# A change to a kernel

A Trainium2 kernel in raw Bass. Each change is traced through the code before it is run; then its result is given, and at the end why.

## The inputs

From the reference program:

~~~python
D_MODEL = 1024
BATCH = 1
SEQ = 512
DEPTH = 2
EPS = 1e-6
GRID_W = 64
POOL_WINDOWS = (2, 4, 8, 16)
N_POOL_GROUPS = 4
POOL_GROUP_DIM = D_MODEL // 8
POOL_DIM = N_POOL_GROUPS * POOL_GROUP_DIM
ATT_HEADS = 8
ATT_KV_HEADS = 2
ATT_HEAD_DIM = D_MODEL // 16
ATT_Q_DIM = ATT_HEADS * ATT_HEAD_DIM
ATT_KV_DIM = ATT_KV_HEADS * ATT_HEAD_DIM
Q_BLOCK = 128
ROPE_THETA = 10000.0
EVEN_IN_DIM = POOL_DIM + ATT_Q_DIM + 2 * ATT_KV_DIM
EVEN_MIX_DIM = POOL_DIM + ATT_Q_DIM
MLSTM_HEADS = 8
MLSTM_QK_DIM = D_MODEL // 16
MLSTM_V_DIM = D_MODEL // 8
MLSTM_QK_WIDTH = MLSTM_HEADS * MLSTM_QK_DIM
MLSTM_V_WIDTH = MLSTM_HEADS * MLSTM_V_DIM
N_GATES = 4 * MLSTM_HEADS
ODD_IN_DIM = 2 * MLSTM_QK_WIDTH + 2 * MLSTM_V_WIDTH + N_GATES
CONV_K = 5
CHUNK = 128
FFN_HIDDEN = -(-8 * D_MODEL // (3 * 256)) * 256
DEPTH_2 = 1
CHUNK_2 = 64
N_MEM = 256
MEM_HEADS = 4
MEM_HEAD_DIM = D_MODEL // MEM_HEADS
MIX_WIDTH = D_MODEL
HG_WIDTH = MIX_WIDTH // 2
HG_HEADS = 4
SB_HEADS = 8
SB_BLOCK = 128
def setup_inputs(seed=0):
    out = dict(first_inputs(seed))
    for name, value in second_inputs(seed + 1).items():
        if name != "x":
            out[name + "_2"] = value
    return out
def setup_inputs(seed=0):
    import zlib
    import numpy as np
    out = dict(_drawn_inputs(seed))
    spreads = {}
    factors = {'ev_b_pool': 4.911,
     'ev_q_gain': 8.0,
     'ev_k_gain': 8.0,
     'od_conv_b': 8.0,
     'ffn1_norm_2': 8.0,
     'mix_norm_2': 4.08,
     'hg_gnorm_2': 8.0,
     'sb_gnorm_2': 45.242,
     'mem_q_norm_2': 8.0,
     'mem_kv_norm_2': 8.0,
     'ffn2_norm_2': 25.141}
    for name, (base, spread) in spreads.items():
        noise = np.random.default_rng([zlib.crc32(name.encode()), seed]).standard_normal(out[name].shape)
        drawn = base * np.exp(spread * noise) if base else spread * noise
        out[name] = __import__('jax').numpy.asarray(drawn.astype(out[name].dtype))
    for name, factor in factors.items():
        out[name] = (out[name] * factor).astype(out[name].dtype)
    return out
~~~

## The kernel

This version passes the check below. Parts that the changes do not touch are left out, as marked.

~~~python
from contextlib import ExitStack, contextmanager
import numpy as np
import concourse.bass as bass
from concourse import mybir
ALU = mybir.AluOpType
ACT = mybir.ActivationFunctionType
AX = mybir.AxisListType
F32 = mybir.dt.float32
F32R = mybir.dt.float32r
I32 = mybir.dt.int32
P = 128
D = 1024
S = 512
KC = D // P
TB = S // P
FF = 2816
FB = FF // P
N_MEM = 256
# ... lines 19 to 64 left out
    def link(self, ins):
        self.add(ins)
        self.settle()
def program(nc, xT, memT, stream, params, tables, even_tables, mix_tables, w_pool, outT):
    ctx = ExitStack()
    with ctx:
# ... lines 71 to 107 left out
        bank = ctx.enter_context(nc.psum_tensor("bank", [P, 8, 512], F32))
        def col(name, i=0):
            return par[:, PCOL[name] + i:PCOL[name] + i + 1]
# ... lines 111 to 157 left out
        def split_next_hi(act, m, i=0):
            if m + 2 < n_units:
                split_hi(act, m + 2, i)
        def split_next_lo(dve, m, i=0):
            if m + 2 < n_units:
                split_lo(dve, m + 2, i)
# ... lines 164 to 224 left out
            def scalar(self, act, st):
                act.wait_ge(par_loaded, 16)
                nc.scalar.activation(cond[:, :], par[:, PCOL["c"]:PCOL["c"] + KC], ACT.Silu).then_inc(self.silu_done, 1)
                for k in range(KC):
                    self.norm.square(act, k)
                self.norm.take_root(act)
                split_hi(act, 0)
# ... lines 232 to 256 left out
            def vector(self, dve, st):
                dve.wait_ge(par_loaded, 16)
                dve.wait_ge(self.silu_done, 1)
                for n in range(KC - 1):
                    self.add_unit(dve, n)
                    if n == KC - 3:
                        self.norm.take_inverse(dve)
                self.add_unit(dve, KC - 1)
                split_lo(dve, 0)
                self.write_mod(dve, st, 0)
# ... lines 267 to 345 left out
            def high(self, act, k):
                act.wait_ge(scaled, self.c0 + k + 1)
                nc.scalar.activation(h_hi[:, k, :], self.t[:, k, :], ACT.Identity,
                                     bias=self.shift(k)).then_inc(h_hi_done, 1)
            def low(self, dve, k):
                dve.wait_ge(h_hi_done, KC * self.n + k + 1)
                nc.vector.scalar_tensor_tensor(h_lo[:, k, :], self.t[:, k, :], self.shift(k), h_hi[:, k, :],
                                               ALU.add, ALU.subtract).then_inc(h_ready, 1)
# ... lines 354 to 374 left out
            def scalar(self, act, st):
                if not self.begun:
                    self.take_root(act)
                if self.final:
                    return
                for k in range(KC):
                    self.high(act, k)
                    if k == 2 and self.begun:
                        split_hi(act, 1)
                    if k == 2 and self.late is not None:
                        split_next_hi(act, self.late)
# ... lines 386 to 433 left out
            def low(self, dve, k):
                dve.wait_ge(h_hi_done, KC * self.n + k + 1)
                nc.vector.scalar_tensor_tensor(h_lo[:, k, :], x[:, k, :], self.scale(k), h_hi[:, k, :], ALU.mult,
                                               ALU.subtract).then_inc(h_ready, 1)
            def scalar(self, act, st):
                if not self.early:
                    act.wait_ge(unit_used, self.late + 1)
                    for k in range(KC):
                        self.gain(act, k)
                    for k in range(KC - 2, KC):
                        self.square(act, k)
                split_next_hi(act, self.late)
                self.take_root(act)
                act.wait_ge(row_done, self.n + 1)
                nc.scalar.activation(inv_rows[:, :], bank[:, self.ROW, :], ACT.Copy).then_inc(self.rows_done, 1)
            def vector(self, dve, st):
                if self.early:
                    self.low(dve, KC - 1)
                else:
                    for k in range(KC):
                        self.low(dve, k)
                for k in range(1 if self.early else KC - 2, KC):
                    self.add_square(dve, k)
                self.take_inverse(dve)
                split_next_lo(dve, self.late)
# ... lines 459 to 483 left out
            def scalar(self, act, st):
                for u in range(4):
                    if self.during:
                        self.during.prepare_scalar(act, u)
                    if u < 3:
                        split_next_hi(act, self.m0 + u)
                    if not (self.after.deferred and u == 3):
                        for b in range(2):
                            self.after.square(act, 2 * u + b)
                if self.after.late is None:
                    split_next_hi(act, self.last_unit)
# ... lines 495 to 705 left out
        class ToFeatures:
# ... lines 707 to 723 left out
            def group_squares(self, act, st, g):
                self.ready(act, g)
                if g:
                    act.wait_ge(self.sq, g)
                for t in range(TB):
                    c = t * self.groups + g
                    ins = nc.scalar.activation(self.junk[:, 0:self.group],
                                               self.rows[:, t, g * self.group:(g + 1) * self.group], ACT.Square,
                                               accum_out=self.sums[:, c:c + 1])
                    if t < TB - 1:
                        st.link(ins)
                    else:
                        ins.then_inc(self.sq, 1)
            def take_roots(self, act):
                act.wait_ge(self.sq, self.groups)
                four = 4.0 if self.gate_tanh else 1.0
                nc.scalar.activation(self.roots, self.sums, ACT.Sqrt, bias=col("eps4") if self.gate_tanh else eps,
                                     scale=four / self.group).then_inc(self.root, 1)
            def gate_rows(self, dve, b):
                dve.wait_ge(self.sq, self.per_chunk * (b + 1))
# ... lines 744 to 750 left out
            def take_inverses(self, dve, st):
                dve.wait_ge(self.root, 1)
                st.link(nc.vector.reciprocal(self.inv, self.roots))
            def scale_rows(self, dve, b):
                if self.gate is not None:
                    dve.wait_ge(self.gated, b + 1)
                for a in range(self.per_chunk):
                    g = self.per_chunk * b + a
                    c = slice(g * self.group, (g + 1) * self.group)
                    inv = self.inv.rearrange("p (t g) -> p t g", t=TB)[:, :, g:g + 1]
                    nc.vector.tensor_tensor(self.rows[:, :, c], self.rows[:, :, c],
                                            inv.to_broadcast([P, TB, self.group]), ALU.mult).then_inc(
                                                self.rows_ready, 1)
            def high(self, act, b):
                act.wait_ge(self.turned, b + 1)
                out, src = h_hi[:, self.first + b, :], bank[:, self.banks[b % 2], :]
                if self.gain:
                    ins = nc.scalar.activation(out, src, ACT.Identity, bias=0.0, scale=self.gain(b))
                else:
                    ins = nc.scalar.activation(out, src, ACT.Copy)
                ins.then_inc(self.hi, 1)
            def low(self, dve, b):
                dve.wait_ge(self.hi, b + 1)
                out, src, hi = (h_lo[:, self.first + b, :], bank[:, self.banks[b % 2], :],
                                h_hi[:, self.first + b, :])
                if self.gain:
                    ins = nc.vector.scalar_tensor_tensor(out, src, self.gain(b), hi, ALU.mult, ALU.subtract)
                else:
                    ins = nc.vector.tensor_tensor(out, src, hi, ALU.subtract)
                ins.then_inc(self.lo, 1)
# ... lines 781 to 791 left out
            def scalar(self, act, st):
                if self.group:
                    self.take_roots(act)
                for b in range(self.n):
                    self.high(act, b)
            def vector(self, dve, st):
                if self.group:
                    self.take_inverses(dve, st)
                    for b in range(2):
                        self.scale_rows(dve, b)
                for b in range(self.n):
                    if self.group and b + 2 < self.n:
                        self.scale_rows(dve, b + 2)
                    self.low(dve, b)
# ... lines 806 to 814 left out
        class Softmax:
# ... lines 816 to 856 left out
            def vector(self, dve, st):
                for s in range(self.n + 2):
                    if s < self.n:
                        dve.wait_ge(self.scored, s + 1)
                        st.link(nc.vector.tensor_reduce(self.mx[:, s:s + 1], bank[:, 4 + s % 2, 0:self.keys], AX.X,
                                                        ALU.max))
                        nc.vector.tensor_scalar(self.nm[:, s:s + 1], self.mx[:, s:s + 1], -self.scale, None,
                                                ALU.mult).then_inc(self.max_done, 1)
                    t = s - 2
                    if t >= 0:
                        dve.wait_ge(self.p_done, t + 1)
                        nc.vector.reciprocal(self.rc[:, t:t + 1], self.rs[:, t:t + 1]).then_inc(self.inverted, 1)
                    if s < self.n and self.beside:
                        self.beside.vector_step(dve, st, s)
            def scalar(self, act, st):
                for s in range(self.n + 4):
                    if s < self.n:
# ... lines 874 to 876 left out
                        nc.scalar.activation(self.p[:, s % 4, :], bank[:, 4 + s % 2, 0:self.keys], ACT.Exp,
                                             bias=self.nm[:, s:s + 1], scale=self.scale,
# ... lines 879 to 889 left out
                    if t >= 0:
                        act.wait_ge(self.summed, t + 1)
                        act.wait_ge(self.inverted, t + 1)
                        nc.scalar.activation(self.out(t), bank[:, t % 2, 0:self.n_out], ACT.Copy,
                                             scale=self.rc[:, t:t + 1]).then_inc(self.out_done, 1)
        class Even:
            PAD = 8
            W = S + 2 * PAD
            STEPS = 4 * TB
            u = area(0, 4, W)
            sums = area(4 * W, 2, W)
# ... lines 901 to 905 left out
            qn, sq, t = area(16992, 5, S), area(19552, 2, S), area(20576, 2, S)
# ... lines 907 to 910 left out
            mx, nm, rs, rc, q_root, q_inv, q_scale = (small[:, 32 * a:32 * a + 32] for a in range(7))
# ... lines 912 to 932 left out
            def gpsimd(self, pool):
                st = Steps(pool, sem("pool_steps"))
                pool.wait_ge(unit_used, self.m0 + 1)
# ... lines 936 to 956 left out
            def scalar(self, act, st):
                m = self.m0
                act.wait_ge(unit_used, m + 1)
                nc.scalar.activation(self.sq[:, 0, :], bank[:, 0, :], ACT.Square).then_inc(self.kv_read, 1)
# ... lines 961 to 964 left out
                nc.scalar.activation(self.k_root, bank[:, 4, 0:2 * TB], ACT.Sqrt, bias=eps, scale=1.0 / 64).then_inc(
# ... lines 966 to 969 left out
                for u in (1, 2):
# ... lines 971 to 979 left out
                    for r in range(2):
                        nc.scalar.activation(self.qn[:, 2 * u - 2 + r, :], bank[:, 2 * slot(m + u) + r, :], ACT.Copy,
                                             scale=col("q_gain")).then_inc(self.q_gained, 1)
                    split_next_hi(act, m + u)
                act.wait_ge(self.q_summed, 4)
                nc.scalar.activation(self.q_root, bank[:, 5, 0:32], ACT.Sqrt, bias=eps, scale=1.0 / 64).then_inc(
                    self.q_rooted, 1)
                self.copy_u(act, 0)
                for s in range(self.STEPS + 4):
# ... lines 989 to 994 left out
                    if s < self.STEPS:
# ... lines 996 to 998 left out
                        for h in range(2):
                            c = 2 * s + h
                            nc.scalar.activation(self.p[s % 4][:, h, :], bank[:, 4 + 2 * (s % 2) + h, :], ACT.Exp,
                                                 bias=self.nm[:, c:c + 1], scale=self.q_scale[:, c:c + 1],
# ... lines 1003 to 1016 left out
            def copy_u(self, act, g):
                if g % 2:
                    act.wait_ge(unit_used, self.m0 + 4 + g // 2)
# ... lines 1020 to 1023 left out
            def vector(self, dve, st):
# ... lines 1025 to 1029 left out
                nc.vector.reciprocal(self.k_inv, self.k_root).then_inc(self.k_normed, 1)
# ... lines 1031 to 1046 left out
                for s in range(self.STEPS + 6):
# ... lines 1048 to 1068 left out
                    if s - 1 in self.POOL_STEP:
                        g = self.POOL_STEP.index(s - 1)
                        dve.wait_ge(self.pool_mm, g + 1)
                        nc.vector.tensor_scalar(self.pooled[:, g, :], bank[:, 1, :], col("b_pool", g),
                                                col("pool_scale", g), ALU.add, ALU.mult).then_inc(self.pool_out, 1)
# ... lines 1074 to 1106 left out
            def half(self, pe, u, r):
# ... lines 1108 to 1130 left out
            def tensor(self, pe):
# ... lines 1132 to 1138 left out
                self.sum_pairs(pe, bank[:, 4, :], self.sq[:, 0, :]).then_inc(self.k_summed, 1)
# ... lines 1140 to 1154 left out
                for b in range(2):
                    pe.wait_ge(self.q_squared, b + 1)
                    self.sum_pairs(pe, bank[:, 5, 8 * b:8 * b + 8], self.sq[:, b, :]).then_inc(self.q_summed, 1)
# ... lines 1158 to 1161 left out
                for b in range(2, 4):
                    pe.wait_ge(self.q_squared, b + 1)
                    self.sum_pairs(pe, bank[:, 5, 8 * b:8 * b + 8], self.sq[:, b - 2, :]).then_inc(self.q_summed, 1)
# ... lines 1165 to 1224 left out
        class Mlstm:
            R, H, PAD, REFS = 40, 8, 4, TB - 1
            N = P + 1
# ... lines 1228 to 1233 left out
            gates, fb, ab, lf, f, g, em, ex, ln = (area(16448 + a * S, S) for a in range(9))
# ... lines 1235 to 1238 left out
            qs = [area(a, 2, 3 * P) for a in (3328, 16960, 17728, 16960)]
# ... lines 1240 to 1244 left out
            PIECES = [[(0, 0), (1, 0), (1, 1), (2, 0), (2, 1), (2, 2)], [(0, 1), (0, 2), (0, 3), (1, 2), (1, 3), (2, 3)]]
            def __init__(self, norm):
                self.norm, self.m0 = norm, FIRST_UNIT["odd_in"]
                (self.s_evac, self.s_pe_prep, self.s_dve_prep, self.s_act_prep, self.s_conv, self.s_silu, self.s_keys,
                 self.s_copied, self.s_moved, self.s_landed0, self.s_landed1, self.s_scored, self.s_masked,
                 self.s_weights, self.s_se, self.s_summed, self.s_out) = (
                    sem("mlstm_" + n) for n in ("evac", "pe_prepared", "dve_prepared", "act_prepared", "conv", "silu",
                                                "keys_scaled", "states_copied", "rows_moved", "rows_landed0",
                                                "rows_landed1", "scored", "masked", "weights", "se", "summed", "out"))
# ... lines 1254 to 1260 stand in the diff
                self.tail.wait_chunk(eng, k)
            def load_reach(self, act, h):
                act.dma_start(self.md[h % 2], self.rows[h::32, 0:S].partition_broadcast(P)).then_inc(
                    self.s_landed[h % 2], 16)
            def load_queries(self, act, p):
                for i in range(2):
                    act.dma_start(self.qs[p][64 * i:64 * i + 64, :, :],
                                  self.rows[2 * p + i::32, S:S + 3 * P].partition_broadcast(64)).then_inc(
                                      self.s_moved, 16)
            def exps(self, act, st, q):
                h, d = q // 2, q % 2
                r = h + 32 * d
                act.wait_ge(self.s_masked, q + 1)
                if q >= 2:
                    act.wait_ge(self.s_se, q - 1)
                for a in range(TB):
                    t = slice(a * P, a * P + P)
                    ins = nc.scalar.activation(self.e[q % 2][:, t], self.md[h % 2][:, d, t], ACT.Exp,
                                               bias=self.gcol[:, a * self.R + r:a * self.R + r + 1], scale=-1.0)
                    if a < TB - 1:
                        st.add(ins)
                    else:
                        ins.then_inc(self.s_weights, 1)
                if d and h + 2 < self.H:
                    act.wait_ge(self.s_weights, q + 1)
                    self.load_reach(act, h + 2)
            def copy_state(self, act, i):
                act.wait_ge(self.s_pe_prep, 7 + i)
                nc.scalar.activation(self.c[i].rearrange("p a n -> p (a n)"), bank[:, 4 + i % 4, 0:3 * self.N],
                                     ACT.Copy, scale=64 ** -0.5).then_inc(self.s_copied, 1)
            def scalar(self, act, st):
                R = self.R
                for u in range(9):
                    m, b = self.m0 + u, 2 * slot(self.m0 + u)
                    act.wait_ge(unit_used, m + 1)
                    if u == 0:
                        nc.scalar.activation(self.gates, bank[:, b, :], ACT.Copy).then_inc(self.s_evac, 1)
                    elif u < 5:
                        nc.scalar.activation(self.raw_qk[:, 2 * u - 2:2 * u, 2:2 + S], bank[:, b:b + 2, :],
                                             ACT.Copy).then_inc(self.s_evac, 1)
                    else:
                        h = 2 * (u - 5)
                        for t in range(TB):
                            ins = nc.scalar.activation(
                                self.v[:, t, h:h + 2, 0:P],
                                two_banks(m)[:, t, :].rearrange("p (h n) -> p h n", h=2), ACT.Copy)
                            if t < TB - 1:
                                st.add(ins)
                        ins.then_inc(self.s_evac, 1)
                    split_next_hi(act, m)
                    if u == 2:
                        act.wait_ge(self.s_dve_prep, 1)
                        st.link(nc.scalar.activation(self.ex[0:R, :], self.ab[0:R, :], ACT.Exp, scale=-1.0))
                        nc.scalar.activation(self.ln[0:R, :], self.ex[0:R, :], ACT.Ln, bias=1.0).then_inc(
                            self.s_act_prep, 1)
                    if u == 3:
                        act.wait_ge(self.s_dve_prep, 2)
                        st.add(nc.scalar.activation(self.reach[0:R, :], self.reach[0:R, :], ACT.Exp))
                        nc.scalar.activation(self.em[0:R, :], self.fb[0:R, :], ACT.Exp, scale=-1.0).then_inc(
# ... lines 1320 to 1326 left out
                    if u == 6:
# ... lines 1328 to 1330 left out
                                                 self.s_act_prep, 1)
                        for c in range(8):
                            act.wait_ge(self.s_conv, c + 1)
                            nc.scalar.activation(self.qk[:, c, :], self.acc_of(c), ACT.Silu,
                                                 bias=col("conv_b", c)).then_inc(self.s_silu, 1)
                        self.load_queries(act, 0)
                self.exps(act, st, 0)
                for i in range(8):
                    self.copy_state(act, i)
                self.exps(act, st, 1)
                act.wait_ge(self.s_moved, 48)
                self.load_queries(act, 1)
                for q in range(2, 2 * self.H):
                    h, d = q // 2, q % 2
                    if d == 0:
                        self.take_gate(act, h - 1)
                    self.exps(act, st, q)
                    if q in (5, 9):
                        if q == 9:
# ... lines 1350 to 1361 stand in the diff
                    act.wait_ge(unit_used, m + 1)
                else:
                    act.wait_ge(self.s_pe_prep, 15 + g // 2)
# ... lines 1365 to 1371 stand in the diff
            def gpsimd(self, pool):
                pool.wait_ge(more_loaded, 16)
                for q in range(2 * self.H):
                    h, d = q // 2, q % 2
                    if d == 0:
                        pool.wait_ge(self.s_landed[h % 2], 16 * (h // 2 + 1))
                    hide = table("hide_bwd" if d else "hide_fwd").unsqueeze(1).to_broadcast([P, TB, P])
                    md = self.md[h % 2][:, d, :].rearrange("p (a t) -> p a t", a=TB)
                    nc.gpsimd.tensor_tensor(md, md, hide, ALU.add).then_inc(self.s_masked, 1)
            def vector(self, dve, st):
                R = self.R
                rows = (slice(0, 8), slice(32, 40))
                for u in range(9):
                    m = self.m0 + u
                    if u == 0:
                        dve.wait_ge(unit_used, m + 1)
                        st.add(nc.vector.memset(self.raw_qk[:, :, 0:2], 0.0))
                        st.link(nc.vector.memset(self.raw_qk[:, :, 2 + S:], 0.0))
# ... lines 1390 to 1392 left out
                    split_next_lo(dve, m)
                    if u == 1:
                        dve.wait_ge(self.s_pe_prep, 1)
                        st.link(nc.vector.tensor_scalar(self.fb[0:R, :], bank[0:R, 5, :],
# ... lines 1397 to 1399 left out
                    if u == 2:
                        dve.wait_ge(self.s_act_prep, 1)
                        st.link(nc.vector.scalar_tensor_tensor(self.lf[0:R, :], self.fb[0:R, :], 0.0, self.ln[0:R, :],
# ... lines 1403 to 1417 left out
                        for d, r in enumerate(rows):
                            last = self.m[r, P - 1 + d:P - 1 + d + 2 * P + 1:P]
                            t = slice(0, 3 * P) if d else slice(P, S)
                            st.add(nc.vector.tensor_tensor(
                                self.reach[r, :].rearrange("p (j t) -> p j t", j=3),
                                last.unsqueeze(2).to_broadcast([8, 3, P]),
                                self.m[r, t].rearrange("p (j t) -> p j t", j=3), ALU.subtract))
                            st.add(nc.vector.tensor_tensor(
                                self.picks[r, :, 8 * d:8 * d + 8],
                                ident[r, 32 * d:32 * d + 8].unsqueeze(1).to_broadcast([8, 3, 8]),
                                last.unsqueeze(2).to_broadcast([8, 3, 8]), ALU.mult))
# ... lines 1429 to 1431 left out
                    if 1 <= u < 5:
                        dve.wait_ge(self.s_evac, u + 1)
                        for c in (2 * u - 2, 2 * u - 1):
                            acc = self.acc_of(c)
                            for j in range(5):
                                w = col("conv_w", 8 * j + c)
                                src = self.raw_qk[:, c, j:j + S]
                                if j == 0:
                                    ins = nc.vector.tensor_scalar(acc, src, w, None, ALU.mult)
                                else:
                                    ins = nc.vector.scalar_tensor_tensor(acc, src, w, acc, ALU.mult, ALU.add)
                                if j < 4:
                                    st.link(ins)
                                else:
                                    ins.then_inc(self.s_conv, 1)
                    if u == 5:
                        dve.wait_ge(self.s_pe_prep, 2)
                        st.link(nc.vector.tensor_copy(small[:, 160:480], bank[:, 6, 0:320]))
                        self.factors(st).then_inc(self.s_dve_prep, 1)
# ... lines 1451 to 1470 stand in the diff
            def factors(self, st):
                g = self.gcol.rearrange("p (a r) -> p a r", a=TB)
                peak = bank[:, 6, 320:368].rearrange("p (j c) -> p j c", j=3)
                for d in range(2):
                    for j in range(3):
                        pieces = [i for i, (jj, a) in enumerate(self.PIECES[d]) if jj == j]
                        a0, n = self.PIECES[d][pieces[0]][1], len(pieces)
                        last = nc.vector.tensor_tensor(
                            self.fac[:, d, pieces[0]:pieces[0] + n, :], g[:, a0:a0 + n, 32 * d:32 * d + 8],
                            peak[:, j:j + 1, 8 * d:8 * d + 8].to_broadcast([P, n, 8]), ALU.subtract)
# ... lines 1481 to 1483 left out
            def scale_keys(self, dve):
                dve.wait_ge(self.s_act_prep, 3)
                for a in range(TB):
                    dve.wait_ge(self.s_pe_prep, 3 + a)
                    for d in range(2):
                        for i, (j, aa) in enumerate(self.PIECES[d]):
                            if aa != a:
                                continue
                            ins = nc.vector.tensor_tensor(
                                self.keys[d][:, i, :].rearrange("p (h n) -> p h n", h=self.H),
                                bank[:, 4 + a, :].rearrange("p (h n) -> p h n", h=self.H),
                                self.fac[:, d, i, :].unsqueeze(2).to_broadcast([P, self.H, 64]), ALU.mult)
                            ins.then_inc(self.s_keys, 1)
            def scale_queries(self, dve, p):
                dve.wait_ge(self.s_moved, 16 + 32 * (p + 1))
                for d in range(2):
                    t = slice(0, 3 * P) if d else slice(P, S)
                    nc.vector.tensor_tensor(self.qs[p][:, d, :], self.qs[p][:, d, :], self.qk[:, p, t],
                                            ALU.mult).then_inc(self.s_keys, 1)
            def weigh(self, dve, q):
                h = q // 2
                dve.wait_ge(self.s_weights, q + 1)
                dve.wait_ge(self.s_scored, h + 1)
                if q >= 2:
                    dve.wait_ge(self.s_summed, q - 1)
                nc.vector.scalar_tensor_tensor(self.se[:, q % 2, :], bank[:, 2 + h % 2, :], 64 ** -0.5,
# ... lines 1510 to 1534 stand in the diff
                    else:
                        ins.then_inc(self.s_out, 1)
            def tensor(self, pe):
                R = self.R
                for u in range(9):
                    m, b = self.m0 + u, 2 * slot(self.m0 + u)
                    pe.wait_ge(lo_split, m + 1)
                    if u >= 2:
                        pe.wait_ge(self.s_evac, u - 1)
# ... lines 1544 to 1551 left out
                    if u == 1:
                        pe.wait_ge(self.s_evac, 1)
# ... lines 1554 to 1557 left out
                    if u == 4:
                        pe.wait_ge(self.s_act_prep, 2)
                        for a, src in ((0, self.em), (1, self.g)):
# ... lines 1561 to 1565 left out
                                         stop=True).then_inc(self.s_pe_prep, 1)
                    if u == 7:
                        pe.wait_ge(self.s_silu, 8)
                        pe.wait_ge(self.s_dve_prep, 3)
                        for a in range(TB):
                            for p in range(4):
                                last = nc.tensor.transpose(bank[:, 4 + a, p * P:p * P + P],
# ... lines 1573 to 1593 stand in the diff
                if i >= 4:
                    pe.wait_ge(self.s_copied, i - 3)
                for n, (j, a) in enumerate(self.PIECES[d]):
                    for k in range(2):
                        h = 2 * p + k
                        last = nc.tensor.matmul(bank[64 * k:64 * k + 64, 4 + i % 4, j * self.N:(j + 1) * self.N],
                                                self.keys[d][:, n, h * 64:h * 64 + 64], self.v[:, a, h, :],
# ... lines 1601 to 1603 left out
            def piece(self, pe, r):
                m, t, g = self.m0 + 9 + r // 4, r % 4, r // 2
# ... lines 1606 to 1608 left out
                if r % 2 == 0 and g >= 2:
                    pe.wait_ge(self.s_evac, 8 + g)
# ... lines 1611 to 1618 left out
            def score(self, pe, h):
                if h >= 2:
                    pe.wait_ge(self.s_se, 2 * h - 2)
                half = slice(64 * (h % 2), 64 * (h % 2) + 64)
                for a in range(TB):
                    t = slice(a * P, a * P + P)
                    last = nc.tensor.matmul(bank[:, 2 + h % 2, t], self.qk[half, 4 + h // 2, t], self.qk[half, h // 2, t],
                                            start=True, stop=True)
                last.then_inc(self.s_scored, 1)
# ... lines 1628 to 1646 stand in the diff
            STEPS = LEVELS + 2
            q, k, b = area(0, H, S), area(2048, H, S), area(4096, H, S)
            f = area(6144, H, S)
            out = area(6144, TB, H * P)
            v, gate = area(8192, TB, H * P), area(10240, TB, H * P)
            sq, sk, sv = area(12288, 4, S), area(14336, 4, S), area(16384, TB, 512)
            diff, e, kq = area(18432, 2, S), area(19456, 2, S), area(20480, 2, S)
            near, far = area(21504, 2, S), area(22528, 2, 768)
# ... lines 1655 to 1657 left out
            def __init__(self, norm):
                self.norm, self.m0 = norm, FIRST_UNIT["mix_in"]
                (self.s_evac, self.s_f, self.s_lf, self.s_b, self.s_diff, self.s_e, self.s_kq, self.s_mm, self.s_cp,
                 self.s_summed, self.s_out, self.s_lb) = (
                    sem("hgrn_" + n) for n in ("evac", "f", "lf", "b", "diff", "e", "kq", "mm", "cp", "summed", "out",
                                               "lb"))
                self.tail = ToFeatures("hgrn_rows", self.out, 0, 4, group=P, junk=self.junk, gate=self.gate,
                                       gain=lambda b: col("hg_gnorm", b), cols=32,
                                       ready=lambda act, g: act.wait_ge(self.s_out, g + 1))
# ... lines 1667 to 1669 left out
            def scalar(self, act, st):
                act.wait_ge(self.s_lb, 1)
                nc.scalar.activation(self.lbt[:, 8:16], self.lbt[:, 0:8], ACT.Exp).then_inc(self.s_lb, 1)
                for u in range(self.UNITS):
                    m, b = self.m0 + u, 2 * slot(self.m0 + u)
# ... lines 1675 to 1683 left out
                    dst, src, fn, scale = [
# ... lines 1685 to 1689 left out
                    nc.scalar.activation(dst, src, fn, scale=scale).then_inc(self.s_evac, 1)
# ... lines 1691 to 1704 left out
            def exponent(self, act, st, g):
# ... lines 1706 to 1726 left out
                for t, (sign, bias) in enumerate(parts):
                    ins = nc.scalar.activation(e[:, t * P:t * P + P], bh[:, t * P:t * P + P], ACT.Exp,
                                               bias=bias, scale=sign)
                    if t < TB - 1:
                        st.add(ins)
                    else:
                        ins.then_inc(self.s_e, 1)
# ... lines 1734 to 1736 left out
            def copy_out(self, act, h):
                act.wait_ge(self.s_summed, h + 1)
                nc.scalar.activation(self.out[:, :, h * P:h * P + P],
                                     bank[:, 7, :].rearrange("p (t n) -> p t n", t=TB),
                                     ACT.Copy).then_inc(self.s_out, 1)
            def vector(self, dve, st):
# ... lines 1743 to 1754 left out
                for u in range(self.UNITS):
# ... lines 1756 to 1762 left out
                    if u == 2:
                        dve.wait_ge(self.s_evac, 2)
# ... lines 1765 to 1804 left out
            def weigh(self, dve, st, g):
                h, l = g // self.STEPS, g % self.STEPS
                n = 1 << l
                dve.wait_ge(self.s_e, g + 1)
                if g >= 2:
                    dve.wait_ge(self.s_mm, g - 1)
                e, kq, k, q = (v.rearrange("p (b z m) -> p b z m", z=2, m=n) for v in
                               (self.e[:, g % 2, :], self.kq[:, g % 2, :], self.k[:, h, :], self.q[:, h, :]))
                st.add(nc.vector.tensor_tensor(kq[:, :, 0, :], k[:, :, 0, :], e[:, :, 0, :], ALU.mult))
                nc.vector.tensor_tensor(kq[:, :, 1, :], q[:, :, 1, :], e[:, :, 1, :], ALU.mult).then_inc(self.s_kq, 1)
            def keep(self, dve, g):
                h, l = g // self.STEPS, g % self.STEPS
                near = self.near[:, h % 2, :].rearrange("p (a t) -> p a t", a=TB)
                far = self.far[:, h % 2, :]
# ... lines 1819 to 1830 left out
                elif l == LEVELS:
                    nc.vector.tensor_copy(far[:, 0:256], src[:, 0:256]).then_inc(self.s_cp, 1)
                else:
                    nc.vector.tensor_copy(far[:, 256:768], src).then_inc(self.s_cp, 1)
            def tensor(self, pe):
                for u in range(self.UNITS):
                    m, b = self.m0 + u, 2 * slot(self.m0 + u)
                    pe.wait_ge(lo_split, m + 1)
                    if u >= 2:
                        pe.wait_ge(self.s_evac, u - 1)
# ... lines 1841 to 1898 left out
            def sum_values(self, pe, h):
                pe.wait_ge(self.s_cp, (h + 1) * (self.STEPS + 1))
                pe.wait_ge(self.s_evac, 6)
                if h:
                    pe.wait_ge(self.s_out, h)
                near, far = self.near[:, h % 2, :], self.far[:, h % 2, :]
# ... lines 1905 to 1912 left out
        class Stick:
            H = 8
            OFF = [0, 512, 896, 1152]
            N = 1280
# ... lines 1917 to 1920 left out
            def __init__(self, hgrn):
                self.hg = hgrn
                (self.s_z, self.s_abs, self.s_ln, self.s_l, self.s_suf, self.s_x, self.s_nx, self.s_a, self.s_o,
                 self.s_out) = (sem("stick_" + n) for n in ("z", "abs", "ln", "l", "suf", "x", "nx", "a", "o", "out"))
                self.tail = ToFeatures("stick_rows", self.out, 4, 4, group=64, junk=self.hg.junk,
                                       gain=lambda b: col("sb_gnorm", b),
                                       ready=lambda act, g: act.wait_ge(self.s_out, g + 1))
# ... lines 1928 to 1931 left out
            def wait_chunk(self, pe, k):
                self.hg.tail.wait_chunk(pe, k)
                if k in (2, 3):
                    self.tail.turn(pe, k - 2)
                self.tail.wait_chunk(pe, k)
            def tensor(self, pe):
                pe.wait_ge(self.hg.s_evac, self.hg.UNITS)
                pe.wait_ge(self.hg.s_cp, self.hg.H * (self.hg.STEPS + 1))
                pe.wait_ge(self.hg.s_out, self.hg.H)
                for i in range(self.H + 2):
                    h = i
                    if h < self.H:
                        half = slice(64 * (h % 2), 64 * (h % 2) + 64)
# ... lines 1945 to 1951 left out
                    if h >= 0:
                        pe.wait_ge(self.s_a, h + 1)
                        if h >= 2:
                            pe.wait_ge(self.s_out, h - 1)
# ... lines 1956 to 1976 left out
            def vector(self, dve, st):
                for i in range(self.H + 1):
# ... lines 1979 to 1989 left out
                    if h >= 0:
# ... lines 1991 to 1997 left out
                        for a in range(TB):
                            ins = nc.vector.tensor_tensor(z[:, self.diag(a)], z[:, self.diag(a)], table("neg_strict"),
# ... lines 2000 to 2002 left out
                            else:
                                ins.then_inc(self.s_nx, 1)
                    h = i
                    if h < self.H:
# ... lines 2007 to 2009 left out
                        for a in range(TB):
                            ins = nc.vector.tensor_tensor(l[:, self.diag(a)], l[:, self.diag(a)], table("strict"),
# ... lines 2012 to 2014 left out
                            else:
                                ins.then_inc(self.s_l, 1)
# ... lines 2017 to 2027 left out
            def scalar(self, act, st):
                act.preload_act_table_set("natural_log_exp_and_others")
                for i in range(self.H + 2):
                    h = i
                    if h < self.H:
# ... lines 2033 to 2035 left out
                        nc.scalar.activation(e, e, ACT.Ln, bias=1.0).then_inc(self.s_ln, 1)
# ... lines 2037 to 2041 left out
                    if h >= 0:
                        act.wait_ge(self.s_o, h + 1)
                        nc.scalar.activation(self.out[:, :, h * 64:h * 64 + 64],
                                             bank[:, 6 + h % 2, 0:256].rearrange("p (t n) -> p t n", t=TB),
                                             ACT.Copy).then_inc(self.s_out, 1)
# ... lines 2047 to 2059 left out
            def scalar(self, act, st):
                self.hg.scalar(act, st)
                self.sb.scalar(act, st)
            def vector(self, dve, st):
                self.hg.vector(dve, st)
                self.sb.vector(dve, st)
# ... lines 2066 to 2069 left out
        class Memory:
            HEADS = 4
            mt, sq, t = area(8192, KC, N_MEM), area(10240, KC, N_MEM), area(12288, KC, N_MEM)
# ... lines 2073 to 2076 left out
            root, rstd = area(23552, N_MEM), area(23808, N_MEM)
            def __init__(self):
                self.m0 = FIRST_UNIT["mem_kv"]
                (self.s_sq, self.s_ms, self.s_root, self.s_scaled, self.s_hi, self.s_lo, self.s_evac) = (
                    sem("mem_" + n) for n in ("sq", "ms", "root", "scaled", "hi", "lo", "evac"))
# ... lines 2082 to 2090 left out
                self.softmax = Softmax("mem", self.HEADS * TB, N_MEM, 256 ** -0.5, scores, values, out, 256, self.p,
                                       self.pt, lambda pe: pe.wait_ge(self.s_evac, 12))
                self.tail = ToFeatures("mem_rows", self.out, 0, KC,
                                       ready=lambda pe: pe.wait_ge(self.softmax.out_done, self.HEADS * TB))
                self.wait_chunk = self.tail.wait_chunk
            def prepare_scalar(self, act, u):
# ... lines 2097 to 2100 left out
                if u == 1:
                    act.wait_ge(self.s_ms, 1)
                    nc.scalar.activation(self.root, bank[:, 5, 0:N_MEM], ACT.Sqrt, bias=eps, scale=1.0 / D).then_inc(
# ... lines 2104 to 2126 left out
            def scalar(self, act, st):
                self.norm.take_root(act)
                for u in range(12):
# ... lines 2130 to 2138 left out
                    nc.scalar.activation(dst, src, ACT.Copy).then_inc(self.s_evac, 1)
# ... lines 2140 to 2145 left out
            def vector(self, dve, st):
                self.norm.take_inverse(dve)
                for u in range(12):
                    split_next_lo(dve, self.m0 + u)
                    if 1 <= u < 5:
                        for k in (2 * u - 2, 2 * u - 1):
                            self.norm.scale_chunk(dve, k)
                        for k in (2 * u - 2, 2 * u - 1):
                            self.norm.low(dve, k)
                self.softmax.vector(dve, st)
                self.tail.vector(dve, st)
# ... lines 2157 to 2198 left out
        even.after, last.begun = last, True
# ... lines 2200 to 2305 left out
            st = Steps(dve, sem("dve_steps"))
# ... lines 2307 to 2416 left out
~~~

## The check

Each version is built for the chip and then run in the instruction-level simulator with its race detector on. The run must end, and the outputs must be finite and agree with the reference within bounds. A version can fail by a data race, a semaphore race, a deadlock, NaN or inf, wrong values, a read of memory that it has not written, or a refusal by the build. The simulator fills memory that was never written with NaN and refuses most reads of bytes that still belong to an earlier tile. The race detector takes semaphore waits and drains, with what follows from them, as order. Queue order serves between TensorE's matmuls and transposes, except in the row-tile case below; on another engine it does not order a compute instruction's write after an earlier compute instruction's read, whatever the distance. It also counts as data races, when nothing orders them, two engines on one PSUM bank and 32-partition quadrant, reads included; two matmuls from different row tiles of one tiling mode into one bank and quadrant; and two Pool instructions in which different Q7 cores both read or both write the same 16 partitions, the cores being counted from each operand's start partition. A wait on an engine's compute instruction covers its earlier compute instructions. Most reads of SBUF or PSUM bytes last written under another tensor's name are refused, padding included.

## Change 1, to the kernel above

~~~diff
--- before.py
+++ after.py
@@ -1254,7 +1254,7 @@
                 self.s_landed = (self.s_landed0, self.s_landed1)
                 self.rows = nc.dram_tensor("mlstm_rows", (self.R, S + 3 * P), F32, kind="Internal").ap()
                 self.tail = ToFeatures("mlstm_rows", self.out, 0, 8, group=P, junk=self.junk, gate=self.o,
-                                       gain=lambda b: col("head_gain", b), gate_tanh=True,
+                                       gain=lambda b: col("head_gain", b), gate_tanh=True, banks=(0, 1),
                                        ready=lambda act, g: act.wait_ge(self.s_out, 2 * (g + 1)))
                 self.gcol, self.emcol = small[:, 320:480], small[:, 160:320]
             def wait_chunk(self, eng, k):
@@ -1350,12 +1350,28 @@
                             act.wait_ge(self.s_summed, 8)
                         act.wait_ge(self.s_moved, 8 * q + 40)
                         self.load_queries(act, (q + 3) // 4)
-                    if d:
+                    if d and h < self.H - 1:
                         self.tail.group_squares(act, st, h - 1)
                 self.take_gate(act, self.H - 1)
-                act.preload_act_table_set("sqrt_and_others")
+                self.take_roots(act, 0, 6)
+                self.tail.high(act, 0)
+                self.tail.group_squares(act, st, self.H - 2)
+                self.tail.high(act, 1)
+                self.tail.high(act, 2)
                 self.tail.group_squares(act, st, self.H - 1)
-                self.tail.scalar(act, st)
+                self.take_roots(act, 6, 8)
+                split_next_hi(act, self.m0 + 12)
+                for b in range(3, self.H):
+                    self.tail.high(act, b)
+            def by_head(self, v, h0, h1):
+                return v.rearrange("p (t g) -> p t g", t=TB)[:, :, h0:h1]
+            def take_roots(self, act, h0, h1):
+                act.wait_ge(self.tail.sq, h1)
+                nc.scalar.activation(self.by_head(self.tail.roots, h0, h1), self.by_head(self.tail.sums, h0, h1), ACT.Sqrt,
+                                     bias=col("eps4"), scale=4.0 / P).then_inc(self.tail.root, 1)
+            def take_inverses(self, dve, st, n, h0, h1):
+                dve.wait_ge(self.tail.root, n)
+                st.link(nc.vector.reciprocal(self.by_head(self.tail.inv, h0, h1), self.by_head(self.tail.roots, h0, h1)))
             def take_gate(self, act, g):
                 m, c = self.m0 + 9 + g // 2, 256 * (g // 2)
                 if g % 2:
@@ -1365,7 +1381,7 @@
                 nc.scalar.activation(self.o[:, 2 * (g % 2):2 * (g % 2) + 2, c:c + 256],
                                      bank[:, g % 2, :].rearrange("p (t n) -> p t n", t=2), ACT.Tanh,
                                      scale=0.5).then_inc(self.s_evac, 1)
-                if g % 2:
+                if g % 2 and g < self.H - 1:
                     split_next_hi(act, m)
             def acc_of(self, c):
                 return self.qk[:, c, :]
@@ -1451,20 +1467,32 @@
                     if u == 7:
                         self.scale_keys(dve)
                 self.scale_queries(dve, 0)
-                for q in range(2 * self.H + 1):
-                    if q < 2 * self.H:
-                        self.weigh(dve, q)
+                for q in range(2 * self.H):
+                    self.weigh(dve, q)
                     if q >= 1:
                         self.divide(dve, st, q - 1)
                     if q % 4 == 2 and q < 14:
                         self.scale_queries(dve, (q + 2) // 4)
                     if q % 4 == 0 and q:
                         split_next_lo(dve, self.m0 + 8 + q // 4)
-                    if q >= 6 and q % 4 in (2, 3):
-                        self.gate(dve, 2 * (q // 4) - 4 + q % 4)
-                for h in (self.H - 2, self.H - 1):
-                    self.gate(dve, h)
-                self.tail.vector(dve, st)
+                    if q >= 4 and q % 2 == 0:
+                        self.gate(dve, q // 2 - 2)
+                self.take_inverses(dve, st, 1, 0, 6)
+                self.tail.scale_rows(dve, 0)
+                self.tail.scale_rows(dve, 1)
+                self.divide(dve, st, 2 * self.H - 1)
+                for b in range(self.H):
+                    self.tail.low(dve, b)
+                    if b < 4:
+                        self.tail.scale_rows(dve, b + 2)
+                    if b == 2:
+                        self.gate(dve, 6)
+                    if b == 3:
+                        self.gate(dve, 7)
+                        self.take_inverses(dve, st, 2, 6, 8)
+                    if 4 <= b < 6:
+                        self.tail.scale_rows(dve, b + 2)
+                split_next_lo(dve, self.m0 + 12)
             def gate(self, dve, h):
                 dve.wait_ge(self.s_evac, 9 + 2 * (h // 2) + 2)
                 self.tail.gate_rows(dve, h)
@@ -1510,25 +1538,21 @@
                                                self.e[q % 2], ALU.mult, ALU.mult).then_inc(self.s_se, 1)
             def divide(self, dve, st, q):
                 h, d = q // 2, q % 2
-                b = 4 + 2 * d
-                num = bank[:, b:b + 2, 0:2 * self.N].rearrange("p a (b n) -> p a b n", b=2)
+                num = bank[:, 4:8, 0:self.N]
                 fl, rc = small[:, 48:52], small[:, 52:56]
                 em = self.emcol.rearrange("p (a r) -> p a r", a=TB)[:, :, h + 32 * d]
                 dve.wait_ge(self.s_summed, q + 1)
-                fl2, em2 = (v.rearrange("p (a b) -> p a b", a=2) for v in (fl, em))
-                st.link(nc.vector.tensor_tensor(fl2, num[:, :, :, P], em2, ALU.max))
-                st.link(nc.vector.scalar_tensor_tensor(fl2, num[:, :, :, P], -1.0, fl2, ALU.mult, ALU.max))
+                st.link(nc.vector.tensor_tensor(fl, num[:, :, P], em, ALU.max))
+                st.link(nc.vector.scalar_tensor_tensor(fl, num[:, :, P], -1.0, fl, ALU.mult, ALU.max))
                 st.link(nc.vector.reciprocal(rc, fl))
                 if d == 0:
-                    nc.vector.tensor_tensor(self.out[:, :, h * P:h * P + P].rearrange("p (a b) n -> p a b n", a=2),
-                                            num[:, :, :, 0:P],
-                                            rc.rearrange("p (a b) -> p a b", a=2).unsqueeze(3).to_broadcast([P, 2, 2, P]),
-                                            ALU.mult).then_inc(self.s_out, 1)
+                    nc.vector.tensor_tensor(self.out[:, :, h * P:h * P + P], num[:, :, 0:P],
+                                            rc.unsqueeze(2).to_broadcast([P, TB, P]), ALU.mult).then_inc(self.s_out, 1)
                     return
                 dve.wait_ge(self.s_out, q)
                 for t in range(TB):
                     out = self.out[:, t, h * P:h * P + P]
-                    ins = nc.vector.scalar_tensor_tensor(out, num[:, t // 2, t % 2, 0:P], rc[:, t:t + 1], out,
+                    ins = nc.vector.scalar_tensor_tensor(out, num[:, t, 0:P], rc[:, t:t + 1], out,
                                                          ALU.mult, ALU.add)
                     if t < TB - 1:
                         st.add(ins)
@@ -1573,21 +1597,22 @@
                                                            self.qk[:, 4 + p, a * P:a * P + P], ident)
                             last.then_inc(self.s_pe_prep, 1)
                 pe.wait_ge(self.s_keys, 12)
-                pe.wait_ge(self.s_evac, 9)
                 for d in range(2):
                     for p in range(4):
+                        pe.wait_ge(self.s_evac, 9 if d or p == 3 else 8)
                         self.add_state(pe, d, p)
                 pieces = 0
                 self.score(pe, 0)
                 for q in range(2 * self.H):
                     if q % 2 and q < 15:
                         self.score(pe, (q + 1) // 2)
-                    while pieces < min(q + 3, 16):
+                    while pieces < min(q + 2, 16):
                         self.piece(pe, pieces)
                         pieces += 1
                     if q == 0:
                         pe.wait_ge(self.s_copied, 8)
                     self.sum_values(pe, q)
+                pe.wait_ge(self.s_evac, 17)
                 self.tail.tensor(pe)
             def add_state(self, pe, d, p):
                 i = 4 * d + p
@@ -1628,19 +1653,17 @@
             def sum_values(self, pe, q):
                 h, d = q // 2, q % 2
                 p, half = h // 2, slice(64 * (h % 2), 64 * (h % 2) + 64)
-                outs = [bank[:, 4 + 2 * d + t // 2, (t % 2) * self.N:(t % 2 + 1) * self.N] for t in range(TB)]
+                outs = [bank[:, 4 + t, 0:self.N] for t in range(TB)]
                 pe.wait_ge(self.s_keys, 12 + 2 * p + d + 1)
-                if q >= 2:
-                    pe.wait_ge(self.s_out, q - 1)
+                if q:
+                    pe.wait_ge(self.s_out, q)
+                for j in range(self.REFS):
+                    nc.tensor.matmul(outs[j + 1 - d], self.qs[p][half, d, j * P:j * P + P], self.c[4 * d + p][half, j, :],
+                                     start=True, stop=False)
                 pe.wait_ge(self.s_se, q + 1)
                 for t in range(TB):
-                    j = t if d else t - 1
-                    far = 0 <= j < self.REFS
-                    if far:
-                        nc.tensor.matmul(outs[t], self.qs[p][half, d, j * P:j * P + P],
-                                         self.c[4 * d + p][half, j, :], start=True, stop=False)
                     last = nc.tensor.matmul(outs[t], self.se[:, q % 2, t * P:t * P + P], self.v[:, t, h, :],
-                                            start=not far, stop=True)
+                                            start=(t == (3 if d else 0)), stop=True)
                 last.then_inc(self.s_summed, 1)
         class Hgrn:
             H = 4
~~~

### Trace

1. Hunks in order.
- Mlstm tail: `banks=(0, 1)`, used by `high`/`low` through `self.banks[b % 2]`.
- ACT `scalar`: squares of groups 6 and 7 move, `preload_act_table_set` goes, roots split into heads 0..5 and 6..7, `split_next_hi(m0+12)` moves. New helpers `by_head`, `take_roots`, `take_inverses` touch `tail.sums`, `roots`, `inv`, `root`.
- `take_gate`: no split for g=7.
- DVE `vector`: divide(15), gates, scales and lows are interleaved; `split_next_lo(m0+12)` goes last.
- `divide`: numerators at `bank[:, 4:8, 0:129]`.
- PE: `s_evac` wait 9 becomes 8 or 9 per state; pieces run to q+2; wait `s_evac` 17 before the tail.
- `sum_values`: one bank per t, wait `s_out >= q`, far matmuls before the `s_se` wait.

2. PSUM groups. For d=0, j=0..2 go to outs[1..3] with start=True, and t=0 gets start=True in the second loop. For d=1, j=0..2 go to outs[0..2], and t=3 starts. Each bank holds exactly one group. The Trainium skill (PSUM) says `first_mm` clears a whole bank's bits, which now hits only its own group. 129 columns fit 512. j equals the old t-1 or t, so the operands agree.

3. Can the far matmuls overwrite unread banks? For q=0, banks 4..7 were read by `copy_state`; `s_copied` 8 precedes. For q=1, `s_out` 1 is divide(0), the last reader. For q=15, `s_out` 15 is divide(14). Closed by `pe.wait_ge(self.s_out, q)`. Their operands: `qs` by `s_keys` 12+2p+d+1, `c` by `s_copied` 8, both before.

4. Does `s_out >= q` make a cycle with DVE? DVE runs weigh(q), then divide(q-1). weigh(2) needs score(1), issued by PE at q=1 before sum_values(1), and exps(2), whose `s_se` 1 is weigh(0). divide(1) then needs `s_summed` 2, from sum_values(1), which needs `s_out` 1 and `s_se` 2. All earlier. At q=15: weigh(15), divide(14), and PE can run sum 15; divide(15) follows. No cycle.

5. `rc` and `fl` reuse: divide(q) waits `s_summed` q+1, whose matmuls waited `s_out` q, so the previous broadcast read of `rc` has finished. `fl` reads are linked. The d=1 accumulate has its `s_out` wait.

6. State adds. v heads 2p, 2p+1 come from unit 5+p, giving `s_evac` 6+p: p=0,1,2 need 6,7,8, and p=3 needs 9. The code waits 8, 8, 8, 9, then 9 for d=1. `s_keys` 12 frees banks 4..7 from DVE. Score(0) and the pieces come after the wait for 9.

7. Pieces. take_gate(g) needs pieces 2g, 2g+1; piece 2g+1 is issued at PE q=2g, before sum_values(2g). Piece 2g needs `s_evac` 8+g, take_gate(g-2), which ACT issues before exps(2g-2), while PE is at q=2g-1. For g=7: piece 14 at q=13 needs 15, take_gate(5). Unit m0+12 is split low at DVE q=8, before piece 12 at q=11. Live.

8. Gates in the DVE loop. gate(0) at q=4 needs `s_evac` 11 (take_gate(1), before exps(4), and weigh(4) already passed) and sq 1. gate(2) at q=8 needs 13, take_gate(3). gate(5) at q=14 needs 15 and sq 6: group 5 follows exps(13) and needs `s_out` 12, given by divide(11). Six gates stand before the tail.

9. Tail run by hand. ACT: take_gate(7), roots 0..5 (sq 6, root 1), high(0). DVE: inverses at root 1, scale 0 and 1 (gated 1, 2), divide(15). PE: sum 15, `s_evac` 9+8=17, turn 0. ACT: group 6 (`s_out` 14), high 1, high 2. DVE: low 0, scale 2, low 1, scale 3, low 2, scale 4, gate 6 (sq 7, issued before high(1)). ACT: group 7 needs `s_out` 16, from divide(15), then roots 6..7 (root 2), high 3. DVE: low 3, scale 5, gate 7 (sq 8), inverses at root 2, low 4, scale 6, low 5, scale 7, low 6, low 7. Each high finds its scale earlier. Turn bodies and their slot waits are left out, but `rows_ready` rises in chunk order.

10. Races on small arrays: the second roots and inverses touch columns t*8+6, t*8+7, while earlier reads cover t*8+0..5. Disjoint bytes. `junk` between groups 5, 6, 7 is covered by `act.wait_ge(self.sq, g)`. The inverse write is linked before `scale_rows`; gated counts order gate before scale. Column order matches `c = t * self.groups + g`.

11. Where do `roots` and `inv` live? They are now written before divide(15) uses `small[:, 48:56]`, and `inv` must survive it. Their placement is left out; Hgrn's `cols=32` next to Stick's default suggests spaced columns, but the printed lines do not decide. No overlap is shown.

12. Banks 0 and 1 for the turns: the last readers are take_gate(6) and (7), covered by `s_evac` 17. divide(15) reads only 4..7, so the early turn no longer meets it. Does the output unit m0+13 write banks 0,1? `slot` is left out. If it alternates and odd_in starts at slot 0, m0+13 lands on banks 2,3, whose weigh reads ended by `s_se` 16. Low(b) reads after high(b) by `hi`, so these two do not meet in a bank.

13. Split of m0+14: hi follows take_gate(7), which waited `unit_used` m0+13; lo comes after low 7. Unit m0+13 uses an earlier split, done at q=12, and its chunks do not need the new one. Removing q=16 and the g=7 split leaves one of each.

14. Removed preload: the Trainium skill (ScalarE) says the compiler back end places a load before each activation needing one, so Sqrt stays right. `high` writes `h_hi` chunk 0 after turned 1, behind all pieces on PE. The roots' `[P,4,6]` operands are ordinary 3-D patterns.

15. Weighing: the printed lines show no fault. The riskiest new access is the far matmul into banks shared by both directions, closed by `pe.wait_ge(self.s_out, q)`; next are the unseen `roots`/`inv` columns against `fl`/`rc` and the unseen slot of m0+13. The forecast is a pass, with a race or wrong values as the residual risk.

Verdict before the run: it passes the check (chance of passing: 77 in 100).

### Result

The version passed the check. It also gave the right result on a Trainium2 chip.

## Why change 1 passed

A near version failed with a data race:

~~~text
PsumBankConflict: PSUM bank conflict (core 0): PE WRITE(bank) and the earlier DVE READ(bank) both use PSUM bank 4, partitions 0-31, and nothing orders them: the earlier instruction is DVE instruction #420 and engine PE is only synchronized with DVE instructions through #415.
Prior Instruction I-3111 : DVE TensorTensor wait:S[dve_steps]>=109 out=[dt.float32@work_63_set:[[25600, 128], [1024, 4], [1, 128]]] in=[dt.float32@bank_set+2048:[[4096, 128], [512, 4], [1, 128]], dt.float32@small_61_set+52:[[512, 128], [1, 4], [0, 128]]] op=AluOpType.mult  update:S[mlstm_out]++1
[cut]
~~~

From that version to this one (the hunks that bear on the fault; 8 others are left out):

~~~diff
--- before.py
+++ after.py
@@ -1539,5 +1539,5 @@
             def divide(self, dve, st, q):
                 h, d = q // 2, q % 2
-                num = bank[:, 4:8, q % 3 * self.N:(q % 3 + 1) * self.N]
+                num = bank[:, 4:8, 0:self.N]
                 fl, rc = small[:, 48:52], small[:, 52:56]
                 em = self.emcol.rearrange("p (a r) -> p a r", a=TB)[:, :, h + 32 * d]
@@ -1654,8 +1654,8 @@
                 h, d = q // 2, q % 2
                 p, half = h // 2, slice(64 * (h % 2), 64 * (h % 2) + 64)
-                outs = [bank[:, 4 + t, q % 3 * self.N:(q % 3 + 1) * self.N] for t in range(TB)]
+                outs = [bank[:, 4 + t, 0:self.N] for t in range(TB)]
                 pe.wait_ge(self.s_keys, 12 + 2 * p + d + 1)
-                if q >= 3:
-                    pe.wait_ge(self.s_out, q - 2)
+                if q:
+                    pe.wait_ge(self.s_out, q)
                 for j in range(self.REFS):
                     nc.tensor.matmul(outs[j + 1 - d], self.qs[p][half, d, j * P:j * P + P], self.c[4 * d + p][half, j, :],
~~~

The tight spot is `sum_values`. The change puts both directions in banks 4..7, one bank per t, where the earlier kernel gave direction 0 banks 4 and 5 and direction 1 banks 6 and 7. The matmuls of pass q therefore write the banks that `divide(q - 1)` reads. `if q: pe.wait_ge(self.s_out, q)` holds them until that divide has finished.

The near version placed passes in different columns, `q % 3 * self.N`, and waited only `if q >= 3`, for `q - 2`. The message names a DVE TensorTensor reading bank 4 at column 0 and updating `mlstm_out`: the multiply of an even divide with q a multiple of 3, likely `divide(0)`. The PE instruction is not named; it is likely a matmul of `sum_values(1)`, which waited for no `s_out` at all. DVE runs `weigh(1)` before `divide(0)`, so the `s_se` wait does not cover that read either.

Different columns do not help. The rule, given by the message and by the Trainium skill on PSUM, is one bank and 32-partition quadrant, whatever the address. The skill describes such a TensorE-write and VectorE-read collision as a hardware error with wrong data; the near version on a chip is not run. Starting all far groups is sound because each bank holds one group.

The trace in hindsight. The forecast was right. Step 3 decided it: it names `divide(0)` as the last reader before q=1, `divide(14)` before q=15, and closes both with `pe.wait_ge(self.s_out, q)`. Step 4 shows that this stricter wait makes no cycle, and step 2 that each bank holds one group. Recounting gives `take_gate(k)` raising `s_evac` to 10+k, hence 17 for k=7; piece 2g first issued at q=2g-1; and unit m0+13 split at q=12, all as written. 

Steps 11 and 12 rested on left-out lines: the columns of `roots` and `inv`, and a guess at `slot`. Step 9 left the turn bodies open. The pass settles that none of these fails the check.

To carry over. When alternating PSUM banks for successive accumulation passes are merged, check that each TensorE write waits for the VectorE read of the immediately preceding pass. Separate columns inside the bank do not replace that wait.
